# A change to a kernel

A Trainium2 kernel in raw Bass. Each change is traced through the code before it is run; then its result is given, and at the end why.

## The inputs

From the reference program:

~~~python
D_MODEL = 1024
BATCH = 1
SEQ = 1024
DEPTH = 1
N_META = 16
GRID_W = 64
BRANCH_W = D_MODEL // 2
D_MIX = 3 * BRANCH_W
NORM_EPS = 1e-6
NA_HD = 64
NA_HEADS = BRANCH_W // NA_HD
WIN_R = 8
WIN_C = 16
GLA_HEADS = 4
GLA_DV = BRANCH_W // GLA_HEADS
GLA_DK = GLA_DV // 2
GLA_KW = GLA_HEADS * GLA_DK
GLA_LR = 16
GLA_NORMALIZER = 16.0
GLA_CHUNK = 64
GLA_NORM_EPS = 1e-5
RW_N = 64
RW_HEADS = BRANCH_W // RW_N
RW_W_LORA = 64
RW_A_LORA = 64
RW_V_LORA = 32
RW_GN_EPS = 64e-5
CONV_W = 3
NA_COLS = 4 * BRANCH_W
GLA_COLS = 2 * GLA_KW + 2 * BRANCH_W + 2 * GLA_LR
RW_SHIFT_COLS = 3 * BRANCH_W + 2 * RW_W_LORA + 2 * RW_A_LORA
RW_COLS = RW_SHIFT_COLS + BRANCH_W
P_IN = NA_COLS + GLA_COLS + RW_COLS
_first_inputs = first_inputs
_narrow_inputs = first_inputs
DEPTH_2 = 2
N_MIXERS = 2
HEAD_DIM = 64
N_Q_HEADS = D_MODEL // HEAD_DIM
N_KV_HEADS = N_Q_HEADS // 4
GQA_GROUP = N_Q_HEADS // N_KV_HEADS
WINDOW = 128
BLOCK = 128
ROT_DIM = HEAD_DIM // 4
ROPE_THETA = 500000.0
def setup_inputs(seed=0):
    out = dict(first_inputs(seed))
    for name, value in second_inputs(seed + 1).items():
        if name != "x":
            out[name + "_2"] = value
    return out
def setup_inputs(seed=0):
    import zlib
    import numpy as np
    out = dict(_drawn_inputs(seed))
    spreads = {}
    factors = {'attn_sink_2': 64.0, 'lru_b_rgate_2': 55.421, 'lru_b_igate_2': 33.595}
    for name, (base, spread) in spreads.items():
        noise = np.random.default_rng([zlib.crc32(name.encode()), seed]).standard_normal(out[name].shape)
        drawn = base * np.exp(spread * noise) if base else spread * noise
        out[name] = __import__('jax').numpy.asarray(drawn.astype(out[name].dtype))
    for name, factor in factors.items():
        out[name] = (out[name] * factor).astype(out[name].dtype)
    return out
~~~

## The kernel

This version passes the check below. Parts that the changes do not touch are left out, as marked.

~~~python
from contextlib import ExitStack, contextmanager
import numpy as np
import concourse.bass as bass
from concourse import mybir
F32 = mybir.dt.float32
I32 = mybir.dt.int32
U32 = mybir.dt.uint32
ALU = mybir.AluOpType
ACT = mybir.ActivationFunctionType
AX = mybir.AxisListType
P = 128
D = 1024
# ... lines 13 to 18 left out
COLS = X0 + SEQ
NT = SEQ // P
# ... lines 21 to 34 left out
DECAY = float(np.exp(-0.5))
ALPHA = 4 ** 0.25
LN_EPS = 1e-5
NE, FF, CAP = 16, 1024, 128
HALF_FF = FF // 2
SLABS = 24
# ... lines 41 to 43 left out
        self.sem, self.n = sem, 0
    def up(self, by=1):
        self.n += by
        return self.sem, by
    def now(self):
        return self.sem, self.n
# ... lines 50 to 67 left out
    def sem(self, name):
        t = Tally(self.ctx.enter_context(self.nc.semaphore(f"{name}_{self.number}")))
        self.tallies.append(t)
        return t
# ... lines 72 to 74 left out
        for first in [n for n in numbers if n - 1 not in numbers]:
# ... lines 76 to 89 left out
        st = Stage(k, sb, ctx)
        yield st
        st.restart()
def constants(k, sb):
    gp, done = k.nc.gpsimd, k.constants_done
    c = {name: sb(name, [P, P], F32) for name in ("ident", "ones", "before", "after", "upto", "from")}
    c.update((name, sb(name, [P, CH], F32)) for name in ("upto64", "from64"))
# ... lines 97 to 101 left out
    def keep_where(ap, cols, base, col, part):
        gp.wait_ge(*done.now())
        gp.affine_select(out=ap, in_=ap, compare_op=ALU.is_ge, fill=0.0, base=base, pattern=[[col, cols]],
                         channel_multiplier=part).then_inc(*done.up())
    for name, conds in (("ident", [(0, 1, -1), (0, -1, 1)]), ("ones", []), ("before", [(-1, 1, -1)]),
# ... lines 107 to 112 left out
    k.first = [sb(f"first_block{i}", [P, KD, P], F32) for i in range(2)]
# ... lines 114 to 133 left out
    k.idle_source = c["ones"]
# ... lines 135 to 139 left out
def block_one_norm(k, c, ps, io, hnT, sb):
    nc = k.nc
    with stage(k, sb) as st:
# ... lines 143 to 148 left out
        g_in, zeroed, eps_set = st.sem("norm_g_in"), st.sem("hnT_zeroed"), st.sem("eps_set")
# ... lines 150 to 154 left out
        bank = lambda i, half: ps[2 * (i % 3) + half]
# ... lines 156 to 168 left out
        def gpsimd(gp):
            gp.memset(hnT[:, :, 0:M0], 0.0).then_inc(*zeroed.up())
        def scalar(ac):
            ac.preload_act_table_set("natural_log_exp_and_others")
            for i in range(n):
# ... lines 174 to 180 left out
                ac.activation(stat[i][0:r, 0:1], stat[i][0:r, 0:1], ACT.Ln, bias=eps[0:r, :],
                              scale=1.0 / D).then_inc(*logged.up())
                ac.wait_ge(*logged.now())
                ac.activation(stat[i][0:r, 1:2], stat[i][0:r, 0:1], ACT.Exp, scale=-0.5).then_inc(*rooted.up())
# ... lines 185 to 223 left out
def project(pe, ps, w, src, spans, banks, out_rows=P):
# ... lines 225 to 239 left out
def attention_branch(k, c, ps, io, hnT, mix, sb):
    nc = k.nc
    with stage(k, sb) as st:
# ... lines 243 to 289 left out
        for b, (kind, p) in enumerate(blocks):
            at[kind, p] = (b, sum(len(span_of[x]) for x, _ in blocks[:b]))
        turns_before = lambda s: 5 * sum(s > at[K, p][1] for p in range(NP))
        kind_of = [kind for kind, _ in blocks for _ in span_of[kind]]
        def taken(s):
            by_vector = kind_of[s] == G
            return (gated if by_vector else copied).sem, sum((x == G) == by_vector for x in kind_of[:s + 1])
# ... lines 297 to 316 left out
        def setup_gpsimd(gp):
            def select(ap, base, part, h, r, q):
                gp.wait_ge(*mask_built.now())
                gp.affine_select(out=ap, in_=ap, compare_op=ALU.is_ge, fill=NEG, base=base,
# ... lines 321 to 365 left out
        def images_ready(p, rb):
            done = [2 * (3 * len(ROWS[x]) + (x in (1, 2))) for x in range(4)]
            return p * sum(done) + sum(done[:rb + 1])
# ... lines 369 to 628 left out
        def vector(ve):
            scale = CH ** -0.5
# ... lines 631 to 634 left out
            ve.tensor_scalar(b2, b2, 1.0 / scale, None, ALU.mult).then_inc(*biased.up())
# ... lines 636 to 638 left out
            for t in range(steps + 3):
# ... lines 640 to 651 left out
                if t < steps:
# ... lines 653 to 656 left out
                    for i in (2 * t, 2 * t + 1):
                        x, w = KIND[item(i)[2]], LONG[rb] * WIDE
                        ve.tensor_tensor_reduce(
                            s_sb[i % 6][:, 0:w], bank(i)[:, 0:w], image[i % 2][rb][:, x, :, :].rearrange("p r c -> p (r c)"),
                            scale, lowest[:, 0:1], ALU.add, ALU.max, stat[u][:, 0, i % 2:i % 2 + 1]).then_inc(*chain.up())
# ... lines 662 to 675 left out
def keep_masks(st, gp, done):
    keep = st.sb("keep", [P, 2, COLS])
    gp.memset(keep[:, :, :], 1.0).then_inc(*done.up())
    gp.wait_ge(*done.now())
    for d, at in ((0, 0), (1, CH - 1)):
        gp.memset(keep[:, d, :].rearrange("p (c t) -> p c t", t=CH)[:, :, at:at + 1], 0.0).then_inc(*done.up())
    return keep
def chunk_sums(ve, out, x, keep, d):
    if d == 0:
        return [ve.tensor_tensor_scan(out[:, :], keep[:, 0, :], x[:, :], 0.0, ALU.mult, ALU.add)]
    back = slice(COLS - 1, X0 - 1, -1)
    return [ve.tensor_tensor_scan(out[:, 0:X0], keep[:, 0, 0:X0], x[:, 0:X0], 0.0, ALU.mult, ALU.add),
            ve.tensor_tensor_scan(out[:, back], keep[:, 1, back], x[:, back], 0.0, ALU.mult, ALU.add)]
# ... lines 689 to 696 left out
def gla_branch(k, c, ps, io, hnT, mix, sb):
    nc = k.nc
    with stage(k, sb) as st:
        PAIRS, GROUPS = 2, NC // RB
# ... lines 701 to 703 left out
        gd, up = st.sb("gla_gd", [48, COLS]), st.sb("gla_up", [48, 2 * P])
# ... lines 705 to 711 left out
        S = [st.sb(f"gla_state{d}", [P, NC + 2, P]) for d in range(2)]
# ... lines 713 to 724 left out
        keep = keep_masks(st, nc.gpsimd, g)
# ... lines 726 to 730 left out
        units += [("sum", 0, j, h) for j in range(2) for h in range(2)]
        units += [("gate", p, j, h) for p in range(2) for h in range(2) for j in range(2)]
        units += [("sum", 1, j, h) for j in range(2) for h in range(2)]
# ... lines 734 to 740 left out
        def claim(pe, *name):
            u = number[name]
            before = sum(reads(units[x]) for x in range(u % 3, u, 3))
# ... lines 744 to 749 left out
        def emptied_by(*name):
            u = number[name]
            return emptied[u % 3].sem, sum(reads(units[x]) for x in range(u % 3, u + 1, 3))
# ... lines 753 to 800 left out
        def gpsimd(gp):
# ... lines 802 to 804 left out
            for h in HALF:
                for d, sign in ((0, 1), (1, -1)):
                    gp.wait_ge(*g.now())
                    gp.affine_select(out=mask[h, d, :], in_=mask[h, d, :], compare_op=ALU.is_ge, fill=0.0, base=0,
# ... lines 809 to 902 left out
        def sum_tensor(pe, p):
            for j in range(2):
                for h in range(2):
                    claim(pe, "sum", p, j, h)
                    pe.wait_ge(squared.sem, 4 * p + 2 * j + h + 1)
                    pe.matmul(bank("sum", p, j, h)[:, :], c["ones"][:, :],
# ... lines 909 to 977 left out
        def grow_scalar(ac, p, d):
            ac.wait_ge(summed.sem, 3 * p + 1 + 2 * d)
            ends, out = by_chunk(cum[d][:, :]), dec[p][d]
            if d == 0:
                ac.activation(out[:, :], ends[:, :, CH - 1], ACT.Exp, scale=1.0 / 16).then_inc(*ended.up())
            else:
                ac.activation(out[:, 0:1], ends[:, 0:1, CH - 1], ACT.Exp, scale=1.0 / 16).then_inc(*ended.up())
                ac.activation(out[:, 1:], ends[:, 1:, 0], ACT.Exp, scale=1.0 / 16).then_inc(*ended.up())
            ac.activation(lw[d][:, :], cum[d][:, :], ACT.Exp, scale=-1.0 / 16).then_inc(*grown.up())
            ac.wait_ge(*ended.now())
            ac.activation(cum[d][:, :], cum[d][:, :], ACT.Exp, scale=1.0 / 16).then_inc(*grown.up())
# ... lines 989 to 1001 left out
        def root_scalar(ac, p):
            for j in range(2):
                for h in range(2):
                    s = slice(512 * j, 512 * j + 512)
                    ready(ac, "sum", p, j, h)
                    ac.activation(tmp[h][:, s], bank("sum", p, j, h)[:, :], ACT.Ln, bias=eps[:, 0:1],
                                  scale=1.0 / P).then_inc(*done("sum", p, j, h))
                    ac.wait_ge(*emptied_by("sum", p, j, h))
                    ac.activation(tmp[h][:, s], tmp[h][:, s], ACT.Exp, scale=-0.5).then_inc(*rooted.up())
# ... lines 1011 to 1069 left out
        def sums_vector(ve, p, d):
# ... lines 1071 to 1075 left out
            for ins in chunk_sums(ve, cum[d], lw[d], keep, d):
# ... lines 1077 to 1193 left out
def rwkv_branch(k, c, ps, io, hnT, mix, sb):
    nc = k.nc
    with stage(k, sb) as st:
        PAIRS, GROUPS, FULL = 4, 5, 4
# ... lines 1198 to 1201 left out
        SLOTS = NC + 1 + FULL
# ... lines 1203 to 1212 left out
        S, eps = st.sb("rw_state", [P, 2, CH]), st.sb("rw_eps", [P, 1])
# ... lines 1214 to 1293 left out
        keep = keep_masks(st, nc.gpsimd, g)
# ... lines 1295 to 1300 left out
        def setup_gpsimd(gp):
            def select(ap, n, base, col, part):
                gp.wait_ge(*g.now())
                gp.affine_select(out=ap, in_=ap, compare_op=ALU.is_ge, fill=0.0, base=base, pattern=[[col, n]],
# ... lines 1305 to 1708 left out
        def out_tensor(pe, first, last):
            for u in range(first, last):
# ... lines 1711 to 1847 left out
        def copy_raw(ac, raw, bank, first, counted):
            for j, (col, n) in enumerate(SPANS):
                ac.wait_ge(projected.sem, first + j + 1)
                ac.activation(raw[:, 1 + col:1 + col + n], bank[j][:, 0:n], ACT.Copy).then_inc(*counted.up())
# ... lines 1852 to 1868 left out
        def grow_scalar(ac, p, d):
            excl, csum = temps(p)[0][2 * d:2 * d + 2]
            ac.wait_ge(summed.sem, 3 * p + 1 + 2 * d)
            ac.activation(KB[d][:, :, slot_k(d)], by_chunk(csum), ACT.Exp, scale=DECAY).then_inc(*grown.up())
            ends, out = by_chunk(csum), dec[p % 2][d]
            if d == 0:
                ac.activation(out[:, :], ends[:, :, CH - 1], ACT.Exp, scale=-DECAY).then_inc(*ended.up())
            else:
                ac.activation(out[:, 0:1], ends[:, 0:1, CH - 1], ACT.Exp, scale=-DECAY).then_inc(*ended.up())
                ac.activation(out[:, 1:], ends[:, 1:, 0], ACT.Exp, scale=-DECAY).then_inc(*ended.up())
        def alpha_scalar(ac, p, d):
            excl, col = temps(p)[0][2 * d], slice(p, p + 1)
            ac.wait_ge(excluded.sem, 2 * p + d + 1)
            ac.activation(AR[d][:, :, sa], by_chunk(excl), ACT.Exp, scale=-DECAY).then_inc(*first_grown.up())
# ... lines 1883 to 1885 left out
            ac.activation(by_chunk(excl), KB[d][:, :, slot_b(d)], ACT.Identity, bias=vec["one_k_a"][:, col],
                          scale=vec["k_a"][:, col]).then_inc(*alpha_k.up())
# ... lines 1888 to 1920 left out
        def norm_root_scalar(ac, p):
            for i in range(2):
                t = norm_tmp(p, i)
                ac.wait_ge(n_var.sem, 2 * p + i + 1)
                ac.activation(t, ps[6 + i][:, :], ACT.Ln, bias=eps[:, 0:1], scale=1.0 / CH).then_inc(*n_root.up())
                ac.wait_ge(*n_root.now())
                ac.activation(t, t, ACT.Exp, scale=-0.5).then_inc(*n_root.up())
# ... lines 1928 to 1930 left out
        def between_scalar(ac, p):
# ... lines 1932 to 1954 left out
            if new:
# ... lines 1956 to 1959 left out
                ac.activation(kk[:, s0], kx[:, s0], ACT.Square, scale=vec["k_k"][:, p:p + 1]).then_inc(*squared.up())
                if old:
                    ac.wait_ge(qp_ready.sem, 2 * G + 2)
                for d in range(2):
                    ac.activation(AR[d][:, :, sr], by_chunk(temps(p)[0][2 * d + 1]), ACT.Exp, scale=-DECAY).then_inc(*grown.up())
# ... lines 1965 to 1969 left out
                ac.activation(nrm[:, s0], nrm[:, s0], ACT.Exp, scale=-0.5).then_inc(*rooted.up())
# ... lines 1971 to 2026 left out
        def sums_vector(ve, p, d):
# ... lines 2028 to 2030 left out
            for ins in chunk_sums(ve, csum, sig_, keep, d):
# ... lines 2032 to 2308 left out
def block_one_out(k, ps, io, mix, X, sb):
    nc = k.nc
    with stage(k, sb) as st:
        BLOCKS, HALF_K, PAIRS = 12, 6, 4
        wt, first = st.sb("out_w", [P, BLOCKS, D]), st.sb("out_first", [P, BLOCKS, 4 * P])
        third = st.sb("out_third", [P, BLOCKS, 2 * P])
        w_sum, x_sum = st.sb("out_w_sums", [P, 3, HALF_K, 512]), st.sb("out_in_sums", [P, 4, HALF_K, P])
        kept = [k.first[p // 2][:, :, :].rearrange("p k c -> p (k c)")[:, 512 * (p % 2):512 * (p % 2) + 512] for p in range(PAIRS)]
# ... lines 2317 to 2353 left out
        bank = lambda p, name: ps[BANK[p][name]]
        left, right = slice(0, 512), slice(512, 1024)
        ready = lambda b, h: (w_in[b][h].sem, 16)
        weight = lambda b, cols: wt[:, b, cols]
# ... lines 2358 to 2384 left out
        def tensor(pe):
            def raw(p, b):
                m = pe.matmul(bank(p, "12b21")[:, :], rows_of(p)[:, b, row_cols(p, 0)], weight(b, left), start=b == HALF_K,
# ... lines 2388 to 2408 left out
            for p in range(PAIRS):
                if p >= 2:
                    pe.wait_ge(*((third_in.sem, 32) if p == 2 else (fourth_in.sem, 16)))
                if p == 3:
                    product(p, "12b21", block(p, 0, 1), lambda j: weight(HALF_K + j, left))
# ... lines 2414 to 2417 left out
                product(p, "s4b22", x_sum[:, 3], lambda j: weight(HALF_K + j, right))
                pe.wait_ge(w_summed.sem, w_summed_at("t1_5"))
                product(p, "s1t1", x_sum[:, 0], lambda j: weight(j, right))
# ... lines 2421 to 2449 left out
        def vector(ve):
            def sum_weights():
                for j in range(HALF_K):
                    for h in range(2):
                        ve.wait_ge(*ready(j, h))
                    ve.tensor_tensor(weight(j, right), weight(j, right), weight(j, left), ALU.subtract).then_inc(*w_summed.up())
                for j in range(HALF_K):
                    ve.wait_ge(*ready(HALF_K + j, 1))
                    ve.wait_ge(w_summed.sem, w_summed_at(f"t1_{j}"))
                    ve.tensor_tensor(w_sum[:, 0, j, :], weight(HALF_K + j, right), weight(j, right),
                                     ALU.subtract).then_inc(*w_summed.up())
                for j in range(HALF_K):
                    ve.wait_ge(w_summed.sem, w_summed_at(f"t2_{j}"))
                    ve.tensor_tensor(w_sum[:, 1, j, :], w_sum[:, 0, j, :], weight(j, left), ALU.subtract).then_inc(*w_summed.up())
                for j in range(HALF_K):
                    ve.wait_ge(*ready(HALF_K + j, 0))
                    ve.tensor_tensor(w_sum[:, 2, j, :], w_sum[:, 0, j, :], weight(HALF_K + j, left),
# ... lines 2467 to 2469 left out
            def first_joins(p):
                h = h_rows[2 * p % 4][:, left]
                ve.wait_ge(h_in[2 * p % 4].sem, 16 * (p // 2 + 1))
                join(h, kept[p], h)
# ... lines 2474 to 2485 left out
            def later_joins(p):
                u, upper, lower = kept[p], h_rows[2 * p % 4], h_rows[(2 * p + 1) % 4]
# ... lines 2488 to 2517 left out
        def scalar(ac):
# ... lines 2519 to 2524 left out
            def root(t):
                s = stat[t]
                ac.wait_ge(totalled.sem, t + 1)
                ac.activation(s[:, 2:3], s[:, 2:3], ACT.Ln, bias=eps[:, :], scale=1.0 / D).then_inc(*logged.up())
                ac.wait_ge(*logged.now())
                ac.activation(s[:, 3:4], s[:, 2:3], ACT.Exp, scale=-0.5).then_inc(*rooted.up())
# ... lines 2531 to 2559 left out
def transpose_x(nc, c, ps, X, xT, st, x_in=None):
# ... lines 2561 to 2589 left out
def windowed_attention(k, c, ps, io, X, mix, sb):
    nc = k.nc
    with stage(k, sb) as st:
        HQ, HD, PAIRS = 16, 64, 8
# ... lines 2594 to 2612 left out
        w_sum, kept, u4 = st.sb("a_w_sums", [P, 4, 4, P]), st.sb("a_kept", [P, 512]), st.sb("a_u4", [P, 512])
# ... lines 2614 to 2639 left out
        bank = lambda p, name: ps[(made_at(p, name) - 1) % 4]
        first, second = slice(0, 512), slice(512, 1024)
# ... lines 2642 to 2660 left out
        def setup_gpsimd(gp):
# ... lines 2662 to 2664 left out
            for base, col, part in ((0, 1, -1), (2 * P, -1, 1)):
                gp.wait_ge(*g.now())
                gp.affine_select(out=mask[:, :], in_=mask[:, :], compare_op=ALU.is_ge, fill=NEG, base=base,
# ... lines 2668 to 2733 left out
        def block_product(pe, p, name, weights, x):
            back, join = FREED[name]
            if join is None:
# ... lines 2737 to 2792 left out
        def qkv_scalar(ac):
            for p in range(SEVENS):
# ... lines 2795 to 2797 left out
                ac.activation(kept[:, :], bank(p, "11")[:, :], ACT.Copy).then_inc(*copied.up())
# ... lines 2799 to 2840 left out
        def join(ve, out, a, b, op=ALU.add):
            ve.tensor_tensor(out, a, b, op).then_inc(*joined.up())
        def join_raw(ve, s, a, b, op=ALU.add):
# ... lines 2844 to 2847 left out
        def qkv_vector(ve):
            sum_inputs(ve)
            ve.wait_ge(small_in.sem, 64)
            for p in range(SEVENS):
# ... lines 2852 to 2856 left out
                join_raw(ve, s, bank(p, "12b21")[:, :], kept[:, :])
# ... lines 2858 to 2863 left out
                join(ve, kept[:, :], bank(p, "s2t2")[:, :], kept[:, :])
                ve.wait_ge(*joined_at(p, "u2"))
                join(ve, u4[:, :], bank(p, "s1t1")[:, :], kept[:, :])
# ... lines 2867 to 2871 left out
                join(ve, kept[:, :], bank(p, "s3t3")[:, :], kept[:, :])
# ... lines 2873 to 2876 left out
                join_raw(ve, s + 3, kept[:, :], bank(p, "22t4")[:, :], ALU.subtract)
# ... lines 2878 to 2932 left out
        def scalar(ac):
            ac.preload_act_table_set("natural_log_exp_and_others")
            ac.wait_ge(g.sem, g.n)
            for i in range(STEPS):
# ... lines 2937 to 2957 left out
                if t is not None:
# ... lines 2959 to 2964 left out
                    ac.activation(lst[:, 4:5], lst[:, 4:5], ACT.Ln, bias=lst[:, 7:8], scale=1.0 / D).then_inc(*l_chain.up())
                    ac.wait_ge(*l_chain.now())
                    ac.activation(lst[:, 5:6], lst[:, 4:5], ACT.Exp, scale=-0.5).then_inc(*rooted.up())
        def vector(ve):
            ve.wait_ge(g.sem, g.n)
            ve.wait_ge(rotated.sem, LATE)
            for i in range(STEPS):
# ... lines 2972 to 3006 left out
                if t is not None:
# ... lines 3008 to 3018 left out
                for h, half in enumerate((first, second)):
                    t = norm_step(i, 1 + h)
                    if t is not None and t < NT - 1:
# ... lines 3022 to 3026 left out
                for h, half in enumerate((first, second)):
                    t = norm_step(i, 3 + h)
                    if t is not None and t < NT - 1:
# ... lines 3030 to 3062 left out
def lru(k, c, ps, io, X, mix, sb):
    nc = k.nc
    with stage(k, sb) as st:
        BLK, N, PAIRS = 256, 4, 4
        xT, gT = st.sb("xT", [P, KD, SEQ]), st.sb("l_gT", [P, KD, SEQ])
        wb = k.first + [st.sb(f"w_block{i}", [P, KD, P]) for i in (2, 3)]
        w_sum, kept, u4 = st.sb("l_w_sums", [P, 4, 4, P]), st.sb("l_kept", [P, 512]), st.sb("l_u4", [P, 512])
# ... lines 3070 to 3087 left out
        kept_out = [sq[:, 0:512], sq[:, 512:1024], kept[:, :], flat_raw[:, 1536:2048]]
        w3 = w_blocks(io["lru_w_in_2"][0])
        small_in, zeroed, series, grown = st.sem("l_small_in"), st.sem("l_zeroed"), st.sem("l_series"), st.sem("l_series_exp")
# ... lines 3091 to 3095 left out
        scaled_in, decayed, tanhed, moved, united, rooted, first, scanned = (st.sem(n) for n in (
            "scaled_in", "decayed", "tanhed", "moved", "united", "rooted", "first", "scanned"))
# ... lines 3098 to 3116 left out
        bank = lambda use: ps[use % 8]
# ... lines 3118 to 3143 left out
        weight = lambda q, x, down: wb[(2 * q + x) % 4][:, 4 * down:4 * down + 4, :]
# ... lines 3145 to 3151 left out
        def setup_gpsimd(gp):
            gp.memset(raw[:, :, :], 0.0).then_inc(*zeroed.up())
            gp.wait_ge(*zeroed.now())
            gp.memset(eps[:, :], LN_EPS).then_inc(*zeroed.up())
        def setup_scalar(ac):
            ac.wait_ge(series.sem, 1)
            ac.activation(sm[0][:, :, :], sm[0][:, :, :], ACT.Exp).then_inc(*grown.up())
            ac.wait_ge(zeroed.sem, 2)
# ... lines 3160 to 3218 left out
        def tensor(pe):
# ... lines 3220 to 3227 left out
            def projection(q):
# ... lines 3229 to 3232 left out
                product(q, "11", weight(q, 0, 0), b11)
                product(q, "12b21", weight(q, 0, 1), b21)
# ... lines 3235 to 3244 left out
                product(q, "22t4", weight(q, 1, 1), x_part(3))
# ... lines 3246 to 3303 left out
        def scalar(ac):
            def keep(q):
                ac.wait_ge(made.sem, made_at(q, "11"))
                if q:
                    ac.wait_ge(joined.sem, joined_at(q - 1, "21"))
                ac.activation(kept[:, :], bank(use_of(q, "11"))[:, :], ACT.Copy).then_inc(*copied.up())
            def gelu_square(n):
                ac.wait_ge(convolved.sem, 8 * (n + 1))
                for x, last in enumerate(("12", "21")):
                    ac.wait_ge(joined.sem, joined_at(2 * n + 1, last))
                    ac.activation(raw[:, x, 2:2 + SEQ], gT[:, 2 * n + x, :], ACT.Square).then_inc(*gsq.up())
            def gelu_sigmoid(n):
                for x in range(2):
                    ac.wait_ge(gpoly.sem, 4 * n + 2 * x + 2)
                    ac.activation(raw[:, x, 2:2 + SEQ], raw[:, x, 2:2 + SEQ], ACT.Sigmoid,
                                  scale=2 * (2 / np.pi) ** 0.5).then_inc(*gsig.up())
# ... lines 3320 to 3330 left out
            def decay(n, u):
# ... lines 3332 to 3334 left out
                ac.activation(aa[u][:, :], rr[u][:, :], ACT.Exp, scale=rate).then_inc(*decayed.up())
                ac.activation(rr[u][:, :], rr[u][:, :], ACT.Tanh, scale=rate).then_inc(*tanhed.up())
# ... lines 3337 to 3340 left out
            def roots(n, us):
                for u in us:
                    ac.wait_ge(united.sem, 4 * n + u + 1)
                    ac.activation(rr[u][:, :], rr[u][:, :], ACT.Sqrt, scale=-1.0).then_inc(*rooted.up())
            keep(0)
            ac.wait_ge(series.sem, series.n)
            for n in range(N):
                keep(2 * n + 1)
# ... lines 3349 to 3363 left out
                for u in range(4):
                    decay(n, u)
                    if u == 1:
                        keep(2 * n + 2)
# ... lines 3368 to 3376 left out
            for t in range(NT):
# ... lines 3378 to 3381 left out
                ac.activation(s[:, 4:5], s[:, 4:5], ACT.Ln, bias=eps[:, :], scale=1.0 / D).then_inc(*l_chain.up())
                ac.wait_ge(*l_chain.now())
                ac.activation(s[:, 5:6], s[:, 4:5], ACT.Exp, scale=-0.5).then_inc(*rstd.up())
        def vector(ve):
# ... lines 3386 to 3400 left out
            def join_first(q):
                ve.wait_ge(made.sem, made_at(q, "12b21"))
                ve.wait_ge(copied.sem, q + 1)
                join(block_out(q, 0, left), bank(use_of(q, "12b21"))[:, :], kept[:, :])
            def join_second(q):
                ve.wait_ge(made.sem, made_at(q, "s2t2"))
                ve.wait_ge(joined.sem, joined_at(q, "11"))
                join(kept[:, :], bank(use_of(q, "s2t2"))[:, :], kept[:, :])
                ve.wait_ge(joined.sem, joined_at(q, "u2"))
                join(u4[:, :], bank(use_of(q, "s1t1"))[:, :], kept[:, :])
                ve.wait_ge(joined.sem, joined_at(q, "u4"))
                join(block_out(q, 0, right), bank(use_of(q, "s4b22"))[:, :], u4[:, :])
            def join_third(q):
                ve.wait_ge(made.sem, made_at(q, "s3t3"))
                join(block_out(q, 1, right), bank(use_of(q, "s3t3"))[:, :], u4[:, :])
                join(kept[:, :], bank(use_of(q, "s3t3"))[:, :], kept[:, :])
                ve.wait_ge(joined.sem, joined_at(q, "u3"))
                ve.wait_ge(made.sem, made_at(q, "22t4"))
                join(block_out(q, 1, left), kept[:, :], bank(use_of(q, "22t4"))[:, :], ALU.subtract)
            def convolve(n):
                for x, last in enumerate(("12", "21")):
                    ve.wait_ge(joined.sem, joined_at(2 * n, last))
# ... lines 3423 to 3587 left out
        def gpsimd(gp):
            def sum_weights(q):
                a11, a12, a21, a22 = (weight(q, x, down) for x in range(2) for down in range(2))
# ... lines 3591 to 3646 left out
def moe(k, c, ps, io, layer, X, rows, out, sb):
    nc, core = k.nc, k
    with stage(k, sb) as st:
# ... lines 3650 to 3653 left out
        xg, xs, hs = st.sb("m_picked", [P, D]), st.sb("m_picked_T", [P, D]), st.sb("m_hidden_T", [P, FF])
        hid, ys, wr = st.sb("m_hidden", [P, FF]), st.sb("m_ys", [P, D]), k.router[layer]
# ... lines 3656 to 3660 left out
        SLOTS, FAST = 4 + NT, 2
        places, counts = st.sb("m_places", [P, P]), [st.sb(f"m_counts{x}", [P, NT, SLOTS]) for x in range(FAST)]
        row0 = st.sb("m_row", [P, SEQ])
        rank, junk, chosen = st.sb("m_rank", [P, FAST, NT]), [st.sb(f"m_junk{i}", [P, 512]) for i in range(4)], st.sb("m_chosen", [P, NT, P])
        landed = [st.sem(f"slab_landed{i}") for i in range(SLABS + 4)]
        taken, brought, row_in = (st.sem(n) for n in ("logits_taken", "logits_turned", "row_in"))
        rows_saved, rows_out = k.rows_saved, (k.rows_out.sem, 16 * NT * (layer + 1))
        turned, even, odd, logits, maxed, exped, inverted, affed, aff_turned, aff_taken = (st.sem(n) for n in (
            "turned", "even_copied", "odd_copied", "logits", "maxed", "exped", "inverted", "affed", "aff_turned", "aff_taken"))
        topped, top_turned, picked = st.sem("topped"), st.sem("top_turned"), st.sem("picked")
# ... lines 3671 to 3677 stand in the diff
        used, sig, acted, h_turned, h_even, h_odd, y_even, y_odd = (st.sem(n) for n in (
            "used", "sigmoid", "acted", "h_turned", "h_even", "h_odd", "y_even", "y_odd"))
        ln_in, y_in, total = st.sem("ln_in"), [st.sem(f"y_in{t}") for t in range(NT)], [st.sem(f"total{i}") for i in range(2)]
        mean, squared, varied, rooted, scaled, stored, out_done = (st.sem(n) for n in (
# ... lines 3682 to 3684 left out
        dst, lst = x_rows if out is None else out[0], st.sb("m_last_stats", [P, 6])
        grown, y_out, eps = st.sem("grown"), [st.sem(f"y_rows_out{i}") for i in range(4)], st.sb("ln_eps", [P, 1])
        made, kept, joined, w_summed, x_summed = (st.sem(n) for n in (
            "products", "first_kept", "joined", "weights_summed", "tokens_summed"))
        SEVEN = range(FAST, NE - 1)
# ... lines 3690 to 3712 left out
        tokens_of = lambda e: spare[2][:, :, :].rearrange("p k t -> p (k t)") if e in SEVEN and e % 2 == 0 else xs[:, :]
# ... lines 3714 to 3717 left out
        first_kept, u2, u3, c22 = junk
        c21, c12 = row0[:, 0:512], row0[:, 512:1024]
        place = lambda e, i: SLABS + i if e in SEVEN and e % 2 == 0 and i < 4 else i
        slot = lambda e, i: (second[:, i, :, :] if place(e, i) >= SLABS else ring[:, i, :, :])
        quarter = lambda e, q, j: slot(e, 4 * q + j).rearrange("p x c -> p (x c)")
# ... lines 3723 to 3726 left out
        def landed_at(e, i):
            if e in SEVEN and i < 16:
                return quarter_in[quarter_slot(e, i // 4)].sem, 16 * sum(
                    x in SEVEN and quarter_slot(x, i // 4) == quarter_slot(e, i // 4) for x in range(e + 1))
            at = place(e, i)
            return landed[at].sem, 16 * sum(place(x, i) == at and not (x in SEVEN and i < 16) for x in range(e + 1))
# ... lines 3733 to 3744 left out
        def sync(sp):
            def load(e, i):
                sp.dma_start(slot(e, i), slab(e, i)).then_inc(*landed[place(e, i)].up(16))
# ... lines 3748 to 3791 left out
                    sp.wait_ge(used.sem, used_at(e, i + 1))
                    load(e + 1, i)
        def spread_bank(x, t):
# ... lines 3795 to 3805 stand in the diff
            pe.matmul(ps[7][:, 0:P], c["ones"][:, :], c["before"][:, :]).then_inc(*placed.up())
            for k in range(NT + 2):
                if 1 <= k <= NT:
# ... lines 3809 to 3831 left out
                if k >= 2:
                    u = (k - 2) % 3
                    pe.wait_ge(affed.sem, k - 1)
                    if k == 2:
                        pe.wait_ge(places_in.sem, 1)
                    elif k >= 4:
# ... lines 3838 to 3849 stand in the diff
            def turn_tokens(e):
                pe.wait_ge(gathered.sem, 16 * (e + 1))
                for b in range(KD):
                    m = pe.transpose(ps[4 + b // 4][:, (b % 4) * P:(b % 4) * P + P], xg[:, b * P:(b + 1) * P],
                                     c["ident"][:, :])
                m.then_inc(*x_turned.up())
            def turn_hidden(e, h):
                pe.wait_ge(acted.sem, 4 * e + 2 * h + 2)
                for b in range(4 * h, 4 * h + 4):
                    m = pe.transpose(ps[4 + b // 2 % 2][:, (2 * h + b % 2) * P:(2 * h + b % 2) * P + P],
                                     hid[:, b * P:(b + 1) * P], c["ident"][:, :])
# ... lines 3861 to 3867 left out
            def turn_top():
                pe.wait_ge(topped.sem, 3 * CAP // 8)
                pe.wait_ge(acted.sem, 4 * (FAST - 1) + 2)
# ... lines 3871 to 3882 left out
            def weight(e, q):
# ... lines 3884 to 3887 left out
            def first_product(e):
# ... lines 3889 to 3893 left out
                product(first_bank(e), x_quarter(e, 0, 0), weight(e, 0)).then_inc(*made.up())
            def five_products(e):
# ... lines 3896 to 3899 left out
                product(ps[3], summed(3), weight(e, 2)).then_inc(*made.up())
                pe.wait_ge(w_summed.sem, w_summed_at(e, "t2_3"))
                product(ps[1], summed(2), t2).then_inc(*made.up())
                pe.wait_ge(kept.sem, e - SEVEN[0] + 1)
                product(first_bank(e), summed(0), weight(e, 1)).then_inc(*made.up())
# ... lines 3905 to 3911 left out
                product(first_bank(e), x_quarter(e, 0, 1), weight(e, 3)).then_inc(*made.up())
# ... lines 3913 to 3916 left out
            def turn_half(e, i):
                pe.wait_ge((y_even, y_odd)[i].sem, e)
                pe.wait_ge(acted.sem, 4 * e + 2 * i + 2)
                for b in range(4):
                    m = pe.transpose(ps[6 + i][:, b * P:(b + 1) * P], hid[:, 512 * i + b * P:512 * i + (b + 1) * P],
                                     c["ident"][:, :])
                m.then_inc(*h_turned.up())
            def ahead(e):
# ... lines 3925 to 3930 left out
                for d in range(EARLY):
                    multiply(e, d, xs, ps[0:2])
            def eight_products(e):
# ... lines 3934 to 3936 left out
                for d in range(EARLY if e == NE - 1 else 0, KD):
                    multiply(e, d, xs, ps[0:2])
                for d in range(KD):
                    if d == 5:
                        turn_hidden(e, 0)
                    if e == 0 and d == 0:
                        pe.wait_ge(counted.sem, COUNTS[1])
                    if e == 0 and d == 4:
                        list_tensor(pe, 1, ps[7])
                    multiply(e, 8 + d, xs, ps[2:4])
            turn_tokens(0)
            for e in range(NE):
# ... lines 3949 to 3971 left out
                for d in range(KD):
# ... lines 3973 to 3977 left out
                    if d == 1 and e == FAST - 1:
                        turn_top()
                    if d == 6 and e < SEVEN[0] and e != FAST - 1:
                        turn_tokens(e + 1)
                    multiply(e, 16 + d, hs, ps[6:8])
                if e == FAST - 1:
                    turn_tokens(e + 1)
            if out is None:
                keep(52)
        def scalar(ac):
# ... lines 3988 to 3990 left out
            for k in range(NT + 2):
# ... lines 3992 to 4004 left out
                    ac.wait_ge(spread[0].sem, t + 1)
                    ac.activation(row0[:, t * P:t * P + P], spread_bank(0, t), ACT.Copy).then_inc(*row_in.up())
                if k < NT:
# ... lines 4008 to 4013 stand in the diff
                    if t >= 4:
                        ac.wait_ge(y_out[t % 4].sem, 16 * (t // 4))
                    ac.activation(x, X[:, t, :], ACT.Copy, scale=ALPHA).then_inc(*grown.up())
# ... lines 4017 to 4025 left out
            def keep_first(e):
# ... lines 4027 to 4029 left out
                ac.activation(first_kept[:, :], first_bank(e)[:, :], ACT.Copy).then_inc(*kept.up())
            def sigmoid_half(e, i):
                ac.wait_ge(joined.sem, joined_at(e, ("11", "21")[i]))
                ac.activation(hid[:, 512 * i:512 * i + 512], (first_kept[:, :], c21)[i], ACT.Sigmoid).then_inc(*sig.up())
            def copy_half(e, i):
                ac.wait_ge(h_turned.sem, 2 * e + i + 1)
                ac.activation(hs[:, :].rearrange("p (s b r t) -> p s b r t", s=2, b=4, r=2)[:, :, :, i, :],
                              ps[6 + i][:, :].rearrange("p (b s t) -> p s b t", b=4, s=2), ACT.Copy).then_inc(*h_even.up())
            def sigmoid(e, h):
                ac.wait_ge(used.sem, used_at(e, 8 * (h + 1)))
                ac.activation(hid[:, HALF_FF * h:HALF_FF * h + HALF_FF], ps[2 * h][:, :], ACT.Sigmoid).then_inc(*sig.up())
            def copy_hidden(e, h):
                ac.wait_ge(h_turned.sem, 2 * e + h + 1)
                ac.activation(hs[:, 512 * h:512 * h + 256], ps[4][:, 256 * h:256 * h + 256], ACT.Copy).then_inc(*h_even.up())
# ... lines 4044 to 4049 left out
            def row_root(t):
# ... lines 4051 to 4054 left out
                ac.activation(s[:, 1:2], s[:, 1:2], ACT.Ln, bias=eps[:, :], scale=1.0 / D).then_inc(*varied.up())
                ac.wait_ge(*varied.now())
                ac.activation(s[:, 2:3], s[:, 1:2], ACT.Exp, scale=-0.5).then_inc(*rooted.up())
            copy_tokens(0)
            scaled_rows()
            for e in range(NE - 1):
# ... lines 4061 to 4081 left out
                ac.wait_ge(picked.sem, 2 * min(e + 1, FAST + 1))
                ac.activation(ys[:, 0:512], ps[6][:, :], ACT.Copy, scale=gates[:, e:e + 1]).then_inc(*y_even.up())
                if e in SEVEN:
                    ac.activation(ys[:, 512:], ps[7][:, :], ACT.Copy, scale=gates[:, e:e + 1]).then_inc(*y_odd.up())
# ... lines 4086 to 4106 left out
                row_root(t)
            ac.wait_ge(last_chain.sem, 2)
            ac.activation(junk_row[1], xg[:, :], ACT.Square, bias=lst[:, 3:4], accum_out=lst[:, 4:5]).then_inc(*last_squared.up())
            ac.wait_ge(*last_squared.now())
# ... lines 4111 to 4122 stand in the diff
        def count_own_vector(ve, x, t):
            count_vector(ve, x, t, t, t + 1, ALU.is_gt, c["ones"], 2)
            count_vector(ve, x, t, t, t + 1, ALU.is_equal, c["after"], 3)
# ... lines 4126 to 4138 stand in the diff
            for t in range(NT):
                if x:
                    ve.wait_ge(listed[x - 1].sem, 1)
                ve.tensor_scalar(chosen[:, t, :], places[:, :], rank[:, x, t:t + 1], None, ALU.is_equal).then_inc(*marked[x].up())
        def pick_vector(ve, x, bank):
            ve.wait_ge(listed[x].sem, 1)
            ve.tensor_scalar(tokens[:, x:x + 1], bank[:, NE:NE + 1], 0.25, None, ALU.add).then_inc(*picked.up())
            ve.tensor_copy(gates[:, x:x + 1], bank[:, x:x + 1]).then_inc(*picked.up())
        def vector(ve):
            ve.tensor_reduce(aff[:, 0, NE:], c["after"][:, :], AX.X, ALU.add).then_inc(*numbered.up())
# ... lines 4149 to 4155 stand in the diff
                    ve.wait_ge(brought.sem, k)
                    ve.tensor_reduce(stat[u][:, 0:1], ps[2 * u + 1][:, 0:NE], AX.X, ALU.max).then_inc(*maxed.up())
                    ve.wait_ge(*maxed.now())
                    ve.tensor_scalar(stat[u][:, 1:2], stat[u][:, 0:1], -1.0, None, ALU.mult).then_inc(*maxed.up())
# ... lines 4160 to 4163 left out
                if k >= 2:
                    t = k - 2
                    ve.wait_ge(aff_turned.sem, t + 1)
                    ve.tensor_copy(affT[:, t * P:t * P + P], ps[2 * (t % 3)][0:NE, 0:P]).then_inc(*aff_taken.up())
# ... lines 4168 to 4179 stand in the diff
            for t in range(NT):
                count_before_vector(ve, 1, t)
                count_own_vector(ve, 1, t)
                count_behind_vector(ve, 1, t)
# ... lines 4184 to 4192 left out
            def rounds(first, last):
                for i in range(first, last):
                    round_of_eight(i)
            def copy_tokens(e):
                ve.wait_ge(x_turned.sem, e + 1)
                ve.tensor_copy(xs[:, 512:1024], ps[5][:, :]).then_inc(*x_odd.up())
# ... lines 4199 to 4224 left out
            def join(e):
                ve.wait_ge(made.sem, made_at(e, "s2t2"))
                ve.wait_ge(kept.sem, e - SEVEN[0] + 1)
# ... lines 4228 to 4247 left out
                ve.tensor_tensor(hid[:, 0:512], hid[:, 0:512], c12, ALU.mult).then_inc(*acted.up())
# ... lines 4249 to 4254 left out
                ve.tensor_tensor(hid[:, 512:1024], hid[:, 512:1024], c22[:, :], ALU.mult).then_inc(*acted.up())
# ... lines 4256 to 4259 left out
            def act(e, h):
                s = slice(HALF_FF * h, HALF_FF * h + HALF_FF)
                ve.wait_ge(sig.sem, 2 * e + h + 1)
                ve.tensor_tensor(hid[:, s], hid[:, s], ps[2 * h][:, :], ALU.mult).then_inc(*acted.up())
                ve.wait_ge(*acted.now())
                ve.tensor_tensor(hid[:, s], hid[:, s], ps[2 * h + 1][:, :], ALU.mult).then_inc(*acted.up())
            def copy_hidden(e, h):
                ve.wait_ge(h_turned.sem, 2 * e + h + 1)
                ve.tensor_copy(hs[:, 512 * h + 256:512 * h + 512], ps[5][:, 256 * h:256 * h + 256]).then_inc(*h_odd.up())
            def scale_out(e):
# ... lines 4270 to 4274 left out
                ve.wait_ge(picked.sem, 2 * min(e + 1, FAST + 1))
                ve.tensor_scalar(ys[:, 512:], ps[7][:, :], gates[:, e:e + 1], None, ALU.mult).then_inc(*y_odd.up())
# ... lines 4277 to 4298 left out
            ve.tensor_copy(tokens[:, FAST:], ps[0][:, FAST:NE]).then_inc(*picked.up())
            ve.tensor_copy(gates[:, FAST:], ps[0][:, NE + FAST:2 * NE]).then_inc(*picked.up())
# ... lines 4301 to 4356 left out
            ve.scalar_tensor_tensor(ys[:, :], xg[:, :], lst[:, 3:4], g, ALU.add, ALU.mult).then_inc(*last_chain.up())
            ve.wait_ge(*last_chain.now())
            ve.wait_ge(last_rooted.sem, 2)
            ve.scalar_tensor_tensor(ys[:, :], ys[:, :], lst[:, 5:6], b, ALU.mult, ALU.add).then_inc(*last_done.up())
        def gpsimd(gp):
# ... lines 4362 to 4364 left out
            def sum_tokens(e):
# ... lines 4366 to 4373 left out
                gp.wait_ge(x_summed.sem, x_summed_at(e, "s1"))
                gp.tensor_tensor(x_sum(2), x_sum(0), a11, ALU.subtract).then_inc(*x_summed.up())
                gp.wait_ge(x_summed.sem, x_summed_at(e, "s2"))
                gp.tensor_tensor(x_sum(3), a12, x_sum(2), ALU.subtract).then_inc(*x_summed.up())
# ... lines 4378 to 4383 stand in the diff
            for e in range(NE - 1):
                if e < SEVEN[0]:
                    gp.wait_ge(x_turned.sem, e + 1)
                    gp.wait_ge(picked.sem, 2 * min(e + 2, FAST + 1))
# ... lines 4388 to 4404 left out
                gp.indirect_dma_start(y_rows[:, :], bass.IndirectOffsetOnAxis(ap=tokens[:, e:e + 1], axis=0), ys[:, :],
# ... lines 4406 to 4412 left out
            gp.indirect_dma_start(dst[:, :], bass.IndirectOffsetOnAxis(ap=tokens[:, NE - 1:NE], axis=0), ys[:, :],
# ... lines 4414 to 4419 left out
        def norm_sync(sp):
# ... lines 4421 to 4429 left out
            if out is None:
# ... lines 4431 to 4459 left out
        ps = [ctx.enter_context(nc.psum_tensor(f"bank{i}", [P, 512], F32)) for i in range(8)]
# ... lines 4461 to 4484 left out
def rope_tables():
# ... lines 4486 to 4488 left out
    cos, sin, turn = np.ones((P, SEQ), np.float32), np.zeros((P, SEQ), np.float32), np.zeros((P, P), np.float32)
# ... lines 4490 to 4517 left out
~~~

## The check

Each version is built for the chip and then run in the instruction-level simulator with its race detector on. The run must end, and the outputs must be finite and agree with the reference within bounds. A version can fail by a data race, a semaphore race, a deadlock, NaN or inf, wrong values, a read of memory that it has not written, or a refusal by the build. The simulator fills memory that was never written with NaN and refuses most reads of bytes that still belong to an earlier tile. The race detector takes semaphore waits and drains, with what follows from them, as order. Queue order serves between TensorE's matmuls and transposes, except in the row-tile case below; on another engine it does not order a compute instruction's write after an earlier compute instruction's read, whatever the distance. It also counts as data races, when nothing orders them, two engines on one PSUM bank and 32-partition quadrant, reads included; two matmuls from different row tiles of one tiling mode into one bank and quadrant; and two Pool instructions in which different Q7 cores both read or both write the same 16 partitions, the cores being counted from each operand's start partition. A wait on an engine's compute instruction covers its earlier compute instructions. Most reads of SBUF or PSUM bytes last written under another tensor's name are refused, padding included.

## Change 1, to the kernel above

~~~diff
--- before.py
+++ after.py
@@ -3671,7 +3671,12 @@
         zeroed, numbered, placed, places_in = (st.sem(n) for n in ("zeroed", "numbered", "places", "places_in"))
         spread, ranked, marked, listed = ([st.sem(f"{n}{x}") for x in range(FAST)] for n in (
             "spread", "ranked", "marked", "listed"))
-        counted, first_counts = st.sem("counted"), sum((t > 0) + (t > 4) + 2 + t % 4 for t in range(NT)) + 4
+        counted, first_counts = st.sem("counted"), sum((t > 0) + (t > 4) + 2 for t in range(NT))
+        before_done = lambda t: sum((x > 0) + (x > 4) + 2 for x in range(t)) + (t > 0) + (t > 4)
+        ahead_of = {1: xs[:, 896:1024], 2: xs[:, 640:896], 3: ys[:, 512:896], 4: ys[:, 0:512], 5: xs[:, 0:640],
+                    6: hs[:, 0:768], 7: hid[:, 0:896]}
+        behind = lambda t: ps[7][:, 256 + NT * t:256 + NT * t + t]
+        added, subtracted = st.sem("counts_added"), st.sem("counts_subtracted")
         COUNTS = (first_counts, first_counts + 36)
         gathered, scattered = k.swaps[layer]
         x_turned, x_even, x_odd = (st.sem(n) for n in ("x_turned", "x_even", "x_odd"))
@@ -3795,11 +3800,17 @@
             return ps[2 + t // 4][:, t % 4 * P:t % 4 * P + P] if x else ps[6 + t % 2][:, 0:P]
         def spread_tensor(pe, x, t):
             pe.transpose(spread_bank(x, t), aff[:, t, x:x + 1].broadcast_to([P, P]), c["ident"][:, :]).then_inc(*spread[x].up())
+        def add_counts_tensor(pe, t):
+            pe.wait_ge(counted.sem, before_done(t))
+            for i in range(t):
+                m = pe.matmul(behind(t)[:, i:i + 1], ahead_of[t][:, P * i:P * i + P], c["ones"][:, 0:1])
+            m.then_inc(*added.up())
         def list_tensor(pe, x, bank):
             for t in range(NT):
                 pe.wait_ge(marked[x].sem, t + 1)
                 m = pe.matmul(bank[:, 0:NE + 1], chosen[:, t, :], aff[:, t, :], start=t == 0, stop=t == NT - 1)
             m.then_inc(*listed[x].up())
+        ADDED_AT = {8: (1, 2, 3, 4), 9: (5, 6)}
         def tensor(pe):
             def keep(n):
                 keep_streaming(pe, core, ps[5], n)
@@ -3838,12 +3849,13 @@
                         pe.wait_ge(row_in.sem, k - 3)
                     spread_tensor(pe, 0, k - 2)
                     pe.transpose(ps[2 * u][0:NE, 0:P], aff[:, k - 2, 0:NE], c["ident"][:, :]).then_inc(*aff_turned.up())
-                if k >= NT:
-                    keep(8)
+                for t in ADDED_AT.get(k, ()):
+                    add_counts_tensor(pe, t)
             pe.wait_ge(aff_taken.sem, NT)
             for t in range(NT):
                 spread_tensor(pe, 1, t)
-            keep(16)
+            add_counts_tensor(pe, NT - 1)
+            keep(5)
             list_tensor(pe, 0, ps[4])
             keep(24)
             pe.wait_ge(picked.sem, 2)
@@ -4008,6 +4020,12 @@
                     u = k % 3
                     ac.wait_ge(logits.sem, k + 1)
                     ac.activation(raw[u][:, :], ps[2 * u][:, 0:P], ACT.Copy).then_inc(*taken.up())
+            def subtract_counts(t):
+                ac.wait_ge(added.sem, t)
+                ac.activation(counts[0][:, 0:t, 4 + t:5 + t].rearrange("p i x -> p (i x)"), behind(t), ACT.Copy,
+                              scale=-1.0).then_inc(*subtracted.up())
+            for t in range(1, NT):
+                subtract_counts(t)
             def scaled_rows():
                 for t in range(NT):
                     x = ys[:, :] if t % 4 == 1 else spare[(2, 0, 0, 1)[t % 4]][:, :, :].rearrange("p k t -> p (k t)")
@@ -4111,12 +4129,13 @@
             ac.activation(lst[:, 4:5], lst[:, 4:5], ACT.Ln, bias=eps[:, :], scale=1.0 / D).then_inc(*last_rooted.up())
             ac.wait_ge(*last_rooted.now())
             ac.activation(lst[:, 5:6], lst[:, 4:5], ACT.Exp, scale=-0.5).then_inc(*last_rooted.up())
-        def count_vector(ve, x, t, first, last, op, weight, slot):
+        def count_vector(ve, x, t, first, last, op, weight, slot, kept=None):
             n = last - first
             if counted.n >= 4:
                 ve.wait_ge(counted.sem, counted.n - 3)
             row = ps[2 + first // 4][:, first % 4 * P:first % 4 * P + n * P] if x else row0[:, first * P:last * P]
-            ve.scalar_tensor_tensor(junk[counted.n % 4][:, 0:n * P].rearrange("p (k j) -> p k j", j=P),
+            place = junk[counted.n % 4][:, 0:n * P] if kept is None else kept[:, first * P:last * P]
+            ve.scalar_tensor_tensor(place.rearrange("p (k j) -> p k j", j=P),
                                     row.rearrange("p (k j) -> p k j", j=P), aff[:, t, x:x + 1],
                                     weight[:, :].unsqueeze(1).broadcast_to([P, n, P]), op, ALU.mult,
                                     accum_out=counts[x][:, t, slot:slot + 1]).then_inc(*counted.up())
@@ -4126,13 +4145,15 @@
         def count_before_vector(ve, x, t):
             for i, (first, last) in enumerate(((0, min(t, 4)), (4, t))):
                 if first < last:
-                    count_vector(ve, x, t, first, last, ALU.is_ge, c["ones"], i)
+                    count_vector(ve, x, t, first, last, ALU.is_ge, c["ones"], i, None if x else ahead_of[t])
         def count_behind_vector(ve, x, t):
             for i, (first, last) in enumerate(((t + 1, 4), (max(t + 1, 4), NT))):
                 if first < last:
                     count_vector(ve, x, t, first, last, ALU.is_gt, c["ones"], 4 + i)
         def choose_vector(ve, x):
             ve.wait_ge(counted.sem, COUNTS[x])
+            if x == 0:
+                ve.wait_ge(subtracted.sem, NT - 1)
             ve.tensor_reduce(rank[:, x, :], counts[x][:, :, :], AX.X, ALU.add).then_inc(*ranked[x].up())
             ve.wait_ge(*ranked[x].now())
             ve.wait_ge(places_in.sem, 1)
@@ -4149,7 +4170,7 @@
             ve.wait_ge(*numbered.now())
             for t in range(1, NT):
                 ve.tensor_scalar(aff[:, t, NE:], aff[:, 0, NE:], float(P * t), None, ALU.add).then_inc(*numbered.up())
-            ve.wait_ge(zeroed.sem, FAST)
+            ve.wait_ge(zeroed.sem, FAST + NT - 1)
             for k in range(NT + 2):
                 if 1 <= k <= NT:
                     u = (k - 1) % 3
@@ -4168,12 +4189,6 @@
                     ve.wait_ge(row_in.sem, t + 1)
                     count_before_vector(ve, 0, t)
                     count_own_vector(ve, 0, t)
-                    for i in range(t if t < 4 else 0):
-                        count_vector(ve, 0, i, t, t + 1, ALU.is_gt, c["ones"], 4 + t)
-                    for i in range(4, t):
-                        count_vector(ve, 0, i, t, t + 1, ALU.is_gt, c["ones"], 4 + t)
-            for i in range(4):
-                count_vector(ve, 0, i, 4, NT, ALU.is_gt, c["ones"], 4 + 4)
             choose_vector(ve, 0)
             pick_vector(ve, 0, ps[4])
             ve.wait_ge(spread[1].sem, NT)
@@ -4378,6 +4393,9 @@
                 gp.tensor_tensor(x_sum(1), a11, a21, ALU.subtract).then_inc(*x_summed.up())
             for x in range(FAST):
                 gp.memset(counts[x][:, :, :], 0.0).then_inc(*zeroed.up())
+            for t in range(NT - 1):
+                gp.wait_ge(*zeroed.now())
+                gp.memset(counts[0][:, t, 4:5], float(P * (NT - 1 - t))).then_inc(*zeroed.up())
             gp.wait_ge(*rows_out)
             gp.wait_ge(picked.sem, 2)
             gather(0)
~~~

### Trace

**1. Hunks in order.**
- 3671: `first_counts` loses `t % 4` and `+ 4`. New: `before_done`, the `ahead_of` views into `xs`, `ys`, `hs`, `hid`, `behind(t)` in `ps[7]`, semaphores `added`, `subtracted`.
- 3800: new `add_counts_tensor`, t one-column matmuls into `behind(t)`; `ADDED_AT`.
- 3849: `keep(8)` is replaced by adds at k=8 (t=1..4) and k=9 (t=5,6); add 7 follows the x=1 spreads; `keep(16)` becomes `keep(5)`.
- 4020: ScalarE `subtract_counts(1..7)` reads `behind(t)` and writes `counts[0][:, 0:t, 4+t]`.
- 4129, 4145: the x=0 "before" counts write their masks to `ahead_of[t]` instead of `junk`; `choose_vector(0)` waits `subtracted >= 7`.
- 4170: VectorE waits `zeroed >= 9`.
- 4189: the x=0 "behind" counts are removed, with their `counted` increments and `counted.n - 3` waits.
- 4393: GpSimd seeds `counts[0][:, t, 4]` with `P*(7-t)`.

**2. Counts on `counted`.** Per tile, `(t>0)+(t>4)+2` gives 2,3,3,3,3,4,4,4 for t=0..7, total 26. `count_before_vector` issues one instruction for t=1..4 and two for t=5..7, and `count_own_vector` issues two, so this matches. For x=1: before 10, own 16, behind 3+7=10, total 36, so `COUNTS=(26,62)` holds. `before_done` for t=1..7 is 3, 6, 9, 12, 16, 20, 24. Each value is the increment of the last "before" count of tile t.

**3. The views.** Widths are 128, 256, 384, 512, 640, 768, 896, which is t·P each. `xs` holds 0:640, 640:896 and 896:1024; `ys` holds 0:512 and 512:896. They are disjoint. For t=5 the writes are `kept[:, 0:512]` and `kept[:, 512:640]`, covering what matmuls i=0..4 read, under the same tensor name. Are later writers ordered after the PE reads? `copy_tokens` writes `xs` after `x_turned`, a later PE instruction, and that wait covers the earlier matmuls. `scaled_rows` writes `ys` at t=1 after `subtract_counts(7)` has waited `added >= 7`, so the reads of `ys` by adds 3 and 4 are finished. `hid` and `hs` are written after `used` and `h_turned`, both later PE increments.

**4. Values.** The mask is M[p,j] = row0[tile i, j] >= aff[p, t]. `lhsT.T @ ones` sums over p, giving for token j of tile i the number of tile-t tokens with a value ≤ its own. The number strictly greater is 128 minus that. The seed `P*(7-i)` covers the 7−i later tiles; for i=0 it is 896, less slots 5..11. Slot 4+t runs 5..11, inside `SLOTS = 12` and clear of slot 4. The ranks are unchanged. Each matmul is single; even if it clears the bank's written bits, the Trainium skill (PSUM — Partial Sum Buffer) states that data stays readable.

**5. Seeds.** `zeroed` goes 1, 2, then 3..9, each memset behind `gp.wait_ge(*zeroed.now())`. VectorE waits for 9. ScalarE's writes into `counts[0]` follow `added`, which follows `counted`, which follows that wait. The reduce follows `subtracted >= 7`. This closes.

**6. Deadlock?** Add 4 at PE k=8 needs `counted >= 12`. VectorE reaches it at its k=6, needing `row_in >= 5` and `aff_turned >= 5`, both from earlier PE trips. Add 6 at PE k=9 needs 20, from VectorE's k=8, which needs `row_in >= 7`; spread t=6 was issued at PE k=8 before the adds. Add 7 needs 24 and `row_in >= 8`. ScalarE gives that in its k loop before any subtract. No cycle forms.

**7. Bank 7 has new users now.** `spread_bank(0, t)` is `ps[6 + t % 2][:, 0:P]`, so odd t lands in `ps[7]`. `behind(t)` is `ps[7]` columns 264 (t=1), 272:274, 280:283, 288:292, 296:301, 304:310, 312:319, on all 128 partitions. The columns are disjoint from 0:128. The same PSUM page states that two engines on one bank and quadrant collide even on disjoint columns, and the check counts this as a race.

**8. Adds 1..4 against ScalarE's row copies.** At PE k=8 the spread is t=6 into `ps[6]`. The last earlier `ps[7]` read is the copy of t=5, increment `row_in = 6`. The line `pe.wait_ge(row_in.sem, k - 3)` at k=8 gives only 5. Add 1 waits `counted >= 3`, reaching `row_in >= 2` through VectorE; add 4 waits 12, reaching `row_in >= 5`. Does another wait at k=8 cover it? `pe.wait_ge(affed.sem, k - 1)` is 7, the softmax of tile 6, and PE also needs tile 7's `taken` before turning its logits. ScalarE issues `taken` for tile 7 at the end of its k=7, after the row copy printed in the same trip. If that copy is t=k−2=5, a wait on `taken >= 8` covers it. The lines fixing ScalarE's t and PE's wait on `taken` are left out, so this stays open.

**9. Adds 5, 6 against the copy of t=7.** At PE k=9, `row_in >= 6` is waited, then `spread_tensor(pe, 0, 7)` writes `ps[7][:, 0:128]` and increments `spread[0]` to 8. ScalarE passes `ac.wait_ge(spread[0].sem, t + 1)` and reads `ps[7]`, incrementing `row_in` to 8. PE meanwhile issues the `aff_turned` transpose and then `add_counts_tensor(pe, 5)`, whose only wait is `counted >= 16`. That count is tile 5's "before" work at VectorE's k=7, tied to `row_in >= 6` only. Add 6 waits 20, tied to `row_in >= 7`. Neither reaches `row_in >= 8`, and the diff prints every line between the spread and the adds. The ScalarE read waits only on the spread, which precedes the adds. A PE write and a ScalarE read on bank 7, all quadrants, are unordered.

**10. Subtracts against add 7.** `subtract_counts(1)` follows ScalarE's k loop and waits `added >= 1`; it reads `ps[7][:, 264:265]`. PE never waits on `subtracted`. Adds 5 and 6 (`added` 5, 6) and add 7 (`added` 7, waiting `counted >= 24` and `aff_taken >= 8`) write bank 7 with no order against subtracts 1..4. Add 7 also has none against subtracts 5 and 6. The chain from `counted >= 24` reaches ScalarE only up to `row_in = 8`, issued before the first subtract, and VectorE's wait on `subtracted` comes after count 26. This is a second unordered pair on the same bank.

**11. Later use of `ps[7]`.** `list_tensor(pe, 1, ps[7])` follows `marked[1]`, after `choose_vector(0)` waited `subtracted >= 7`, so it is ordered. `keep` writes `ps[5]`, untouched by the change.

**12. Legality.** The `lhsT` is 128×128 fp32 in SBUF and the output is [128,1] fp32 in PSUM. The Copy reads PSUM with an immediate scale and writes SBUF with a step of 12 elements. No SBUF is added, only two semaphores; their total cannot be formed from the printed lines.

**13. Weighing.** Counts, values and progress hold. Steps 9 and 10 each show TensorE writes into bank 7 with no semaphore path to ScalarE reads of bank 7, on every schedule, from printed lines. Step 8 is possible but open. The first certain fault is add 5 at k=9 against the row copy of t=7, so the forecast is a data race by PSUM bank conflict.

Verdict before the run: it fails with a data race (chance of passing: 6 in 100).

### Result

The version failed with a data race.

~~~text
PsumBankConflict: PSUM bank conflict (core 0): Activation READ(bank7) and the earlier PE WRITE(bank7) both use PSUM bank 7, partitions 0-31, and nothing orders them: the earlier instruction is PE instruction #10649 and engine Activation is only synchronized with PE instructions through #10643.
Prior Instruction I-20932 :  PE Matmult out=[dt.float32@bank7_set+300:[[512, 128], [1, 1]]] in=[dt.float32@ones_set:[[128, 128], [1, 1]], dt.float32@m_picked_T_10_set+512:[[1024, 128], [1, 128]]] start_tensor_calc=True stop_tensor_calc=True tile_size=(128, 128) tile_position=(0, 0)  update:S[counts_added_10]++1
Current Instruction I-23142 : ACT Activation wait:S[spread0_10]>=8 out=[dt.float32@m_row_10_set+896:[[1024, 128], [1, 128]]] in=[dt.float32@bank7_set:[[512, 128], [1, 128]], 0, 1, 0] func=ActivationFunctionType.Copy  update:S[row_in_10]++1
~~~

## Trying a fix

Step 9 found it: `m_picked_T_10_set+512` is `xs[:, 512:640]`, so PE #10649, writing `bank7_set+300`, is the last matmul of add 5, and the read into `m_row_10_set+896`, waiting `spread0_10` >= 8, is tile 7's row copy, synchronized through #10643. Step 10 names the same slip and step 8 a possible one, so all three need order.

~~~diff
--- before.py
+++ after.py
@@ -3850,4 +3850,6 @@
                     spread_tensor(pe, 0, k - 2)
                     pe.transpose(ps[2 * u][0:NE, 0:P], aff[:, k - 2, 0:NE], c["ident"][:, :]).then_inc(*aff_turned.up())
+                if k in ADDED_AT:
+                    pe.wait_ge(row_in.sem, k - 1)
                 for t in ADDED_AT.get(k, ()):
                     add_counts_tensor(pe, t)
@@ -4022,5 +4024,5 @@
                     ac.activation(raw[u][:, :], ps[2 * u][:, 0:P], ACT.Copy).then_inc(*taken.up())
             def subtract_counts(t):
-                ac.wait_ge(added.sem, t)
+                ac.wait_ge(added.sem, NT - 1)
                 ac.activation(counts[0][:, 0:t, 4 + t:5 + t].rearrange("p i x -> p (i x)"), behind(t), ACT.Copy,
                               scale=-1.0).then_inc(*subtracted.up())
~~~

PE now waits `row_in` >= 7 at k=8 and >= 8 at k=9, so every issued row copy has left bank 7 before the adds; add 7 inherits that order. The subtracts wait for all seven adds. No add depends on a subtract, and the spreads that the copies wait for are already issued, so no cycle is seen. Counts on the semaphores stay. The risk is a second fault in the borrowed views or in left-out lines. Chance of passing: 83 in 100.

The patched version passed the check.

The run confirms that the patched version passes (it was not run on a chip). The patch cures the fault and gives up overlap: adds no longer run beside row copies, nor subtracts beside adds 5 to 7. At k=8, `row_in` >= 7 also waits for tile 6's copy, which reads `ps[6]`; 6 would do for bank 7. "all three need order" rests, for step 8, on left-out lines. Neither hunk was run alone.

## Why change 1 failed

The rule is that two engines may not use one PSUM bank and 32-partition quadrant unordered, even on disjoint columns. It comes from the message and from the Trainium skill (PSUM — Partial Sum Buffer). Before the change `pe.wait_ge(row_in.sem, k - 3)` ordered the spreads, and the filler `keep(8)` wrote `ps[5]`.

On a chip, by the same page, overlapping accesses raise `PSUM_COLLISION`, status 1004, with wrong reads (not run).

The trace in hindsight. The forecast was right, and step 9 decided it. Steps 2 and 7 hold as well: the counts 26, 36 and 62, `before_done` from 3 to 24 and columns 264 to 319 recount correctly.

Step 8 rested on left-out lines and stayed open. That earlier pair was not reported, so it is likely ordered; the patched version adds a wait there in any case. Step 10's second fault follows from the printed waits but was never reported. The patched version closes it with `ac.wait_ge(added.sem, NT - 1)`.

To carry over. When a change puts new matmul outputs into spare columns of a PSUM bank already in use, list every ScalarE and VectorE access to that bank in the same 32-partition quadrants, the new reads included, and find an order, by semaphore, between each one and each new write. Disjoint columns give no protection.
